# A change to a kernel

A Trainium2 kernel in Tile. Each change is traced through the code before it is run; then its result is given, and at the end why.

## The inputs

From the reference program:

~~~python
D_MODEL = 1024
BATCH = 1
SEQ = 256
DEPTH = 4
CHUNK = 64
N_MIXERS = 3
N_RET = (DEPTH + 2) // 3
N_CONV = (DEPTH + 1) // 3
N_SB = DEPTH // 3
RET_HEADS = 4
RET_DK = D_MODEL // RET_HEADS
RET_DV = 2 * D_MODEL // RET_HEADS
ROPE_BASE = 10000.0
CONV_WIDTH = 31
SB_HEADS = 16
SB_DH = D_MODEL // SB_HEADS
SB_BLOCK = 128
D_FF = 4 * D_MODEL
EPS = 1e-6
kernel_name = "hybrid_ret_conv_stickbreak_trunk"
_drawn_inputs = setup_inputs
def setup_inputs(seed: int = 0) -> dict:
    key = jax.random.key(seed)
    ks = iter(jax.random.split(key, 32))
    f32 = jnp.float32
    def nrm(shape, scale):
        return jax.random.normal(next(ks), shape, f32) * scale
    def gain(shape):
        return 1.0 + 0.02 * jax.random.normal(next(ks), shape, f32)
    D = D_MODEL
    return {
        "x": jax.random.normal(next(ks), (BATCH, SEQ, D), f32),
        "norm_mix": gain((DEPTH, D)),
        "norm_ffn": gain((DEPTH, D)),
        "ret_w_in": nrm((N_RET, D, 6 * D), D ** -0.5),
        "ret_q_norm": gain((N_RET, RET_DK)),
        "ret_k_norm": gain((N_RET, RET_DK)),
        "ret_gn_w": gain((N_RET, 2 * D)),
        "ret_gn_b": nrm((N_RET, 2 * D), 0.01),
        "ret_w_out": nrm((N_RET, 2 * D, D), (2 * D) ** -0.5),
        "conv_pw1_w": nrm((N_CONV, D, 2 * D), D ** -0.5),
        "conv_pw1_b": nrm((N_CONV, 2 * D), 0.01),
        "conv_dw_w": nrm((N_CONV, CONV_WIDTH, D), CONV_WIDTH ** -0.5),
        "conv_dw_b": nrm((N_CONV, D), 0.01),
        "conv_ln_w": gain((N_CONV, D)),
        "conv_ln_b": nrm((N_CONV, D), 0.01),
        "conv_pw2_w": nrm((N_CONV, D, D), D ** -0.5),
        "conv_pw2_b": nrm((N_CONV, D), 0.01),
        "sb_w_in": nrm((N_SB, D, 3 * D), D ** -0.5),
        "sb_q_norm": gain((N_SB, SB_DH)),
        "sb_k_norm": gain((N_SB, SB_DH)),
        "sb_w_out": nrm((N_SB, D, D), D ** -0.5),
        "ffn_w1": nrm((DEPTH, D, D_FF), D ** -0.5),
        "ffn_w2": nrm((DEPTH, D_FF, D), D_FF ** -0.5),
        "final_norm": gain((D,)),
    }
def setup_inputs(seed=0):
    import zlib
    import numpy as np
    out = dict(_drawn_inputs(seed))
    spreads = {}
    factors = {'ret_q_norm': 3.941,
     'ret_k_norm': 3.81,
     'ret_gn_w': 3.886,
     'ret_gn_b': 7.832,
     'conv_pw1_b': 8.0,
     'conv_dw_b': 5.859,
     'conv_ln_w': 5.426,
     'conv_ln_b': 8.0,
     'conv_pw2_b': 7.444,
     'sb_q_norm': 28.374,
     'sb_k_norm': 27.884,
     'final_norm': 8.431}
    for name, (base, spread) in spreads.items():
        noise = np.random.default_rng([zlib.crc32(name.encode()), seed]).standard_normal(out[name].shape)
        drawn = base * np.exp(spread * noise) if base else spread * noise
        out[name] = __import__('jax').numpy.asarray(drawn.astype(out[name].dtype))
    for name, factor in factors.items():
        out[name] = (out[name] * factor).astype(out[name].dtype)
    return out
~~~

## The kernel

This version passes the check below. Parts that the changes do not touch are left out, as marked.

~~~python
import numpy as np
from contextlib import ExitStack
import concourse.bass as bass
import concourse.tile as tile
from concourse import mybir
from concourse._compat import with_exitstack
F32 = mybir.dt.float32
F32R = mybir.dt.float32r
I32 = mybir.dt.int32
AF = mybir.ActivationFunctionType
ALU = mybir.AluOpType
AX = mybir.AxisListType
P = 128
D = 1024
S = 256
DFF = 4096
DEPTH = 4
NM = 3
RH = 4
DK = 256
DV = 512
CH = 64
CW = 31
CW0 = 25
SH = 16
DH = 64
EPS = 1e-6
DST = 6
SB_ORDER = (
# ... lines 30 to 34 left out
PET = (2, 3, 4, 5, 6, 7)
DVT = (0, 1)
NG = 8
HW = S + NG - 1
SW = P + NG // 2 - 1
HL = S + CW
RAWW = 8 * HW
MANUAL = {mybir.EngineType.DVE, mybir.EngineType.PE, mybir.EngineType.Pool, mybir.EngineType.Activation}
NEG = -1e30
OUT_ORDER = [(kb, p) for g in (0, 2) for kb in range(4) for p in (g, g + 1)]
def _b_pair(name, l, c0, nkb):
    return [(name, l, "b", kb, c0) for kb in range(nkb)]
# ... lines 47 to 86 left out
PLAN = _plan()
NUNIT = len(PLAN)
UPC = 2
NCHUNK = NUNIT // UPC
# ... lines 91 to 101 left out
        o.reshape(P, nk, nc_)[...] = blk.reshape(nk, P, nc_).transpose(1, 0, 2)
    return out
def _param_cols():
    off, cols = 0, {}
    def add(key, n):
        nonlocal off
        cols[key] = off
        off += n
# ... lines 110 to 120 left out
    add("pw2b", 8)
    add("sq", 1)
    add("sk", 1)
    return cols, off
PCOL, NPCOL = _param_cols()
NP0 = 2 * DEPTH * 8
def _pack_params(inp):
    out = np.zeros((P, NPCOL), np.float32)
    def put(key, vec):
        v = vec.reshape(-1, P).T
        out[:, PCOL[key] : PCOL[key] + v.shape[1]] = v
    put("norm_mix", inp["norm_mix"])
    put("norm_ffn", inp["norm_ffn"])
# ... lines 134 to 151 left out
    put("pw2b", inp["conv_pw2_b"][0])
    out[:DH, PCOL["sq"]] = inp["sb_q_norm"][0]
    out[DH:, PCOL["sq"]] = inp["sb_q_norm"][0]
    out[:DH, PCOL["sk"]] = inp["sb_k_norm"][0]
    out[DH:, PCOL["sk"]] = inp["sb_k_norm"][0]
    return out
def _const_cols():
    off, cols = 0, {}
    for key, n in [
        ("id", P), ("neg", P), ("U", P), ("m1", P), ("sc", 4), ("o32", 32), ("id32", 32), ("sel", 4),
        ("cos", S), ("sin", S), ("D", RH * 384),
    ]:
        cols[key] = off
        off += n
    return cols, off
CCOL, NCCOL = _const_cols()
def _consts():
    out = np.zeros((P, NCCOL), np.float32)
    def put(key, a):
        out[:, CCOL[key] : CCOL[key] + a.shape[1]] = a
    r = np.arange(P)
    put("id", np.eye(P))
# ... lines 174 to 177 left out
    put("id32", np.tile(np.eye(32), (4, 1)))
    put("sel", (r[:, None] // 32 == np.arange(4)[None, :]) / 32)
    put("sc", np.tile(np.array([[1 / 1024, 1 / 512, 1 / 256, 1 / 128]]), (P, 1)))
# ... lines 181 to 187 left out
    same = key // CH == tok // CH
# ... lines 189 to 194 left out
def v3(ap, a, b):
    return ap.rearrange("p (a b) -> p a b", a=a, b=b)
class Trunk:
    def __init__(self, ctx, tc, xT, w, prm, cst, fin, gn, out):
        self.tc, self.nc = tc, tc.nc
        self.w_d, self.out_d, self.x_d, self.fin_d, self.gn_d = w, out, xT, fin, gn
        pool = lambda name, bufs, **k: ctx.enter_context(tc.tile_pool(name=name, bufs=bufs, **k))
# ... lines 202 to 217 left out
        self.prm0 = self.cp.tile([P, NP0], F32, name="prm0", tag="prm0")
        self.prm = self.cp.tile([P, NPCOL - NP0], F32, name="prm", tag="prm")
        self.cst = self.cp.tile([P, NCCOL], F32, name="cst", tag="cst")
        self.rawt = self.raw.tile([P, RAWW], F32, name="raw0", tag="raw")
        self.raw1 = self.raw.tile([P, RAWW], F32, name="raw1", tag="raw")
        self.ones = self.tmp().bitcast(mybir.dt.bfloat16)[:, :512]
        nc.gpsimd.memset(self.ones, 1.0)
        self.warm(11)
        self.x = []
        for p in range(4):
            t = self.cp.tile([P, 512], F32, name=f"x{p}", tag=f"x{p}")
            nc.sync.dma_start(t, xT[:, p * 512 : (p + 1) * 512])
            self.x.append(t)
            if p == 0:
                nc.sync.dma_start(self.prm0, prm[:, :NP0])
            s = slice((p % 2) * 1024, (p % 2 + 1) * 1024)
            nc.sync.dma_start((self.rawt, self.raw1)[p // 2][:, s], w[p // 2][:, s])
        n = CCOL["D"]
# ... lines 236 to 239 left out
    def warm(self, n):
        ps = self.mis()
        for _ in range(n):
            self.tc.keep_in_program_order(
                self.nc.tensor.matmul(ps, self.ones[:, :P], self.ones, start=True, stop=True, skip_group_check=True)
            )
    def nm(self, s):
        self.n += 1
        return f"{s}_{self.n}"
    def c(self, key, n, o=0):
        return self.cst[:, CCOL[key] + o : CCOL[key] + o + n]
    def p(self, key, o=0, n=1):
        a = PCOL[key] + o
        return self.prm0[:, a : a + n] if a < NP0 else self.prm[:, a - NP0 : a - NP0 + n]
    def sc(self, k):
        return self.c("sc", 1, {1024: 0, 512: 1, 256: 2, 128: 3}[k])
    def acc(self):
        return self.acc_p.tile([P, 512], F32, name=self.nm("acc"), tag="acc")
    def mis(self):
        return self.mis_p.tile([P, 512], F32, name=self.nm("mis"), tag="mis")
    def bigt(self, dt=F32):
        return self.big.tile([P, 512], dt, name=self.nm("big"), tag="big")
    def tmp(self, n=512, dt=F32):
        return self.t2.tile([P, 4 * SW], dt, name=self.nm("t2"), tag="t2")[:, :n]
    def col(self, n, tag):
        return self.colp.tile([P, n], F32, name=self.nm(tag), tag=tag)
    def unit(self, key):
        return self.unit_lo(self.unit_hi(key))
    def unit_hi(self, key):
# ... lines 269 to 271 left out
        if o == 0 and self.un:
            self.rawt = self.raw1
            if self.un > UPC:
                self.rawt = self.raw.tile([P, RAWW], F32, name=self.nm("raw"), tag="raw")
# ... lines 276 to 284 left out
        hi = self.wp.tile([P, 1024], F32R, name=self.nm("wh"), tag="wh")
        lo = self.wp.tile([P, 1024], F32R, name=self.nm("wl"), tag="wl")
        n = 512 if self.un < 2 * UPC else 1024
        cuts = [slice(i, i + n) for i in range(0, 1024, n)]
        for s in cuts:
            nc.scalar.copy(hi[:, s], src[:, s])
        self.un += 1
        return hi, lo, src, cuts
    def unit_lo(self, u):
        hi, lo, src, cuts = u
        for s in cuts:
            self.nc.vector.tensor_sub(lo[:, s], src[:, s], hi[:, s])
        return hi, lo
    def unit_raw(self, key, tag, eng=None):
        n = PLAN.index(key)
        o = n % UPC * 1024
        t = self.wp.tile([P, 1024], F32, name=self.nm(tag), tag=tag)
        (eng or self.nc.sync).dma_start(t, self.w_d[n // UPC][:, o : o + 1024])
        return t
    def table(self, name):
        self.tc.keep_in_program_order(self.nc.scalar.preload_act_table_set(name))
    def split(self, src, eng="act"):
        nc = self.nc
        o = self.bigt(F32R)
        (nc.scalar.copy if eng == "act" else nc.vector.tensor_copy)(o[:, :S], src)
        nc.vector.tensor_sub(o[:, S:], src, o[:, :S])
        return o
# ... lines 312 to 326 left out
    def colsum(self, dst, src, sc, start=True, stop=True):
        return self.nc.tensor.matmul(dst, src, sc, start=start, stop=stop, skip_group_check=True)
    def bcast(self, cols, tag, bufs=2, keep=False):
        nc = self.nc
        ps = self.mis()
        for t in range(2):
            mm = nc.tensor.matmul(
                ps[:, t * P : (t + 1) * P], cols[:, t : t + 1].to_broadcast([P, P]), self.id, start=True, stop=True
            )
            if keep:
                self.tc.keep_in_program_order(mm)
        b = self.bc.tile([P, S], F32, name=self.nm(tag), tag=tag, bufs=bufs)
        nc.scalar.copy(b, ps[:, :S])
        return b
    def bcast_1(self, c, out):
        nc = self.nc
        ps = self.mis()
        nc.tensor.matmul(ps[:, :P], c.to_broadcast([P, P]), self.id, start=True, stop=True)
        nc.scalar.copy(out, ps[:, :P])
    def b2(self, b):
        return b.unsqueeze(1).to_broadcast([P, 2, S])
    def norm_begin(self):
        self.z = [None] * 8
        self.sq = None
    def norm_pair(self, p, wkey, wo, sq=True):
        nc = self.nc
        x = self.x[p]
        if wkey is not None:
            for j in range(2):
                s = slice(j * S, (j + 1) * S)
                wc = self.p(wkey, wo + 2 * p + j)
                z = self.zp.tile([P, 512], F32R, name=self.nm("z"), tag=f"z{2 * p + j}")
                nc.scalar.activation(out=z[:, :S], in_=x[:, s], func=AF.Copy, scale=wc)
                nc.vector.scalar_tensor_tensor(
                    out=z[:, S:], in0=x[:, s], scalar=wc, in1=z[:, :S], op0=ALU.mult, op1=ALU.subtract
                )
                self.z[2 * p + j] = z
        if sq:
            self.norm_sq(p)
    def norm_sq(self, p):
        nc = self.nc
        q = self.tmp()
        nc.scalar.activation(out=q, in_=self.x[p], func=AF.Square)
        if self.sq is None:
            self.sq = q
        else:
            a = self.tmp()
            (nc.vector if p == 3 and self.quick else nc.gpsimd).tensor_add(a, self.sq, q)
            self.sq = a
    def norm_r(self, halves=True):
        nc = self.nc
        sq, n = self.sq, 2
        if halves:
            sq, n = sq[:, :S], 1
            nc.gpsimd.tensor_add(sq, sq, self.sq[:, S:])
        ps = self.mis()
        for t in range(2):
            for j in range(n):
                self.colsum(ps[:, t : t + 1], sq[:, j * S + t * P : j * S + (t + 1) * P], self.sc(1024), j == 0, j == n - 1)
        m = self.col(2, "rm")
        nc.vector.tensor_scalar(out=m, in0=ps[:, :2], scalar1=EPS, scalar2=None, op0=ALU.add)
# ... lines 388 to 390 left out
    def norm_rb(self):
        nc = self.nc
        sq = self.sq[:, :S]
        nc.gpsimd.tensor_add(sq, sq, self.sq[:, S:])
        ps = self.mis()
        nc.tensor.matmul(ps[:, :S], self.c("m1", P), sq, start=True, stop=True)
        b = self.bc.tile([P, S], F32, name=self.nm("rb"), tag="rb")
        nc.vector.tensor_scalar(out=b, in0=ps[:, :S], scalar1=-1.0 / D, scalar2=EPS, op0=ALU.mult, op1=ALU.add)
        nc.vector.reciprocal(out=b, in_=b)
        return b
    def zs(self, k):
        return self.z[k]
    def mm_b(self, ps, w, acts, k0, first, last, before=None):
        nc = self.nc
        wh, wl = v3(w[0], 4, 256), v3(w[1], 4, 256)
        for kk in range(4):
            if before is not None:
                before(kk)
            a = acts(k0 + kk)
            ah, al = a[:, :S], a[:, S:]
            for m in range(2):
                o = ps[:, m * S : (m + 1) * S]
                cs = slice(m * P, (m + 1) * P)
                st = first and kk == 0 and m == 0
                en = last and kk == 3
# ... lines 416 to 419 left out
    def mm_w(self, ps, w, acts, k0, first, last, keep=False, before=None):
        nc = self.nc
        wh, wl = v3(w[0], 4, 256), v3(w[1], 4, 256)
        kw = dict(skip_group_check=True)
        for kk in range(4):
            if before is not None:
                before(k0 + kk)
            a = acts(k0 + kk)
            for m in range(2):
                cs = slice(m * P, (m + 1) * P)
                mm = nc.tensor.matmul(ps[m][:, :S], wl[:, kk, cs], a[:, :S], start=first and kk == 0, stop=False, **kw)
                if keep:
# ... lines 432 to 435 left out
    def pair_b(self, name, l, c0, acts, nkb=2):
        ps = self.acc()
        for kb in range(nkb):
            w = self.unit((name, l, "b", kb, c0))
            self.mm_b(ps, w, acts, kb * 4, kb == 0, kb == nkb - 1)
        return ps
    def pair_w(self, name, l, c0, acts, nkb=2, **keep):
        nc = self.nc
        ps = [self.acc(), self.acc()]
        for kb in range(nkb):
            w = self.unit((name, l, "b", kb, c0))
            self.mm_w(ps, w, acts, kb * 4, kb == 0, kb == nkb - 1, **keep)
        return self.sum_w(ps)
# ... lines 449 to 451 left out
        def onto(a):
            t = self.tmp()
            nc.vector.tensor_mul(v3(t, 2, S), v3(a, 2, S), self.b2(rb))
            nc.vector.tensor_add(x, x, t)
# ... lines 456 to 464 left out
    def sum_w(self, ps):
        nc = self.nc
        o = self.tmp()
        for m in range(2):
            s = slice(m * S, (m + 1) * S)
            nc.scalar.copy(o[:, s], ps[m][:, S:])
            nc.vector.tensor_add(o[:, s], ps[m][:, :S], o[:, s])
        return o
    def pairs_qk(self, name, l, c0):
        nc = self.nc
        ps = [[self.acc(), self.acc()], [self.mis(), self.mis()]]
        kw = dict(skip_group_check=True)
        for kb in range(4):
            w = self.unit((name, l, "qk", kb, c0))
            wh, wl = v3(w[0], 2, 512), v3(w[1], 2, 512)
            for kk, e in ((0, 0), (0, 1), (1, 0), (1, 1)) if kb < 3 else ((0, 0), (1, 0), (0, 1), (1, 1)):
                k = kb * 2 + kk
                z = self.zs(k)
                for m in range(2):
                    cs = slice(e * 256 + m * P, e * 256 + (m + 1) * P)
                    o = ps[e][m]
                    nc.tensor.matmul(o, wh[:, kk, cs], z, start=k == 0, stop=False, **kw)
                    nc.tensor.matmul(o[:, :S], wl[:, kk, cs], z[:, :S], start=False, stop=k == 7, **kw)
        return [self.sum_w(ps[0]), self.sum_w(ps[1])]
    def res_pairs(self, name, l, acts, nkb, group, evac, before=None):
        for g in range(4 // group):
            ps = [self.acc() for _ in range(group)]
            for kb in range(nkb):
                if before is not None:
                    before(kb)
                for p in range(group):
                    w = self.unit((name, l, "b", kb, (g * group + p) * 256))
                    self.mm_b(ps[p], w, acts, kb * 4, kb == 0, kb == nkb - 1)
                    if kb == nkb - 1:
                        evac(g * group + p, ps[p])
    def ffn(self, i, nxt):
# ... lines 501 to 503 left out
        def act(ps):
            t = self.tmp()
            if last:
                nc.vector.scalar_tensor_tensor(
                    out=v3(t, 2, S), in0=v3(ps, 2, S), scalar=0.0, in1=self.b2(rb[0]), op0=ALU.max, op1=ALU.mult
                )
            else:
                nc.scalar.activation(out=t, in_=ps, func=AF.Relu)
            s = self.tmp()
            nc.scalar.activation(out=s, in_=t, func=AF.Square)
            h.extend((self.split(s[:, :S], "dve"), self.split(s[:, S:], "dve")))
        def factor(k):
            if k == (2 if last else 0):
                rb.append(self.bcast(self.r, "rb", keep=True) if last else self.norm_rb())
                for x in held:
                    act(x)
        held = []
        for p in range(16):
# ... lines 522 to 527 left out
            if last and p == 0:
                with self.tc.high_priority():
                    self.norm_r(False)
        acts = lambda k: h[k]
# ... lines 532 to 545 left out
    def final(self, i, acts):
        nc = self.nc
        kw = dict(skip_group_check=True)
        self.table("sqrt_and_others")
        gain = [self.bigt() for _ in range(2)]
        for c in range(2):
            nc.sync.dma_start(gain[c], self.fin_d[:, c * 512 : (c + 1) * 512])
        rows = []
        f = self.cp.tile([P, 24], F32, name="fin", tag="fin")
        for c in range(2):
# ... lines 556 to 565 left out
            for kb, kk, t in steps:
                if kb not in w:
                    w[kb] = self.unit(("ffn_w2", i, "a", kb, c * 512))
                wh, wl = v3(w[kb][0], 2, 512), v3(w[kb][1], 2, 512)
                a = acts(kb * 2 + kk)
                s, sl = slice(t * P, (t + 1) * P), slice(S + t * P, S + (t + 1) * P)
                for n, (l, r) in enumerate(((a[:, s], wh), (a[:, s], wl), (a[:, sl], wh))):
                    self.tc.keep_in_program_order(nc.tensor.matmul(
                        ps[t], l, r[:, kk], start=False, stop=kb * 2 + kk == 31 and n == 2, **kw
                    ))
            if c == 0:
                for t in range(2):
                    q, g, sm = self.tmp(), self.tmp(), f[:, t : t + 1]
                    nc.scalar.activation(out=q, in_=ps[t], func=AF.Square, accum_out=sm)
                    nc.vector.tensor_mul(g, ps[t], gain[c])
                    rows.append(g)
# ... lines 582 to 585 left out
        y = []
        with self.tc.manual_schedule(engines={mybir.EngineType.DVE, mybir.EngineType.Activation}):
            for t in range(2):
                q = self.tmp()
                sm, rt, mh, yt, u = (f[:, k + t : k + t + 1] for k in (6, 8, 10, 12, 14))
                nc.scalar.activation(out=q, in_=ps[t], func=AF.Square, accum_out=sm)
                nc.scalar.activation(out=rt, in_=sm, func=AF.Sqrt, scale=1 / D, bias=f[:, 2 + t : 3 + t])
                nc.vector.tensor_scalar(
                    out=mh, in0=sm, scalar1=-0.5 / D, scalar2=f[:, 4 + t : 5 + t], op0=ALU.mult, op1=ALU.add
# ... lines 595 to 599 left out
                nc.vector.scalar_tensor_tensor(out=g, in0=ps[t], scalar=yt, in1=gain[1], op0=ALU.mult, op1=ALU.mult)
                nc.scalar.activation(out=rows[t], in_=rows[t], func=AF.Copy, scale=yt)
                r = slice(t * P, (t + 1) * P)
                nc.sync.dma_start(self.out_d[r, 512:], g)
                (nc.scalar if t else nc.sync).dma_start(self.out_d[r, :512], rows[t])
    def retention(self, j, nxt):
# ... lines 606 to 611 left out
        for h in range(RH):
            for isk in range(2):
                if j == h == 0:
                    if not isk:
                        first = self.pairs_qk("ret_w_in", j, 0)
                    ps = first[isk]
                else:
                    ps = (self.pair_w if j else self.pair_b)("ret_w_in", j, isk * D + h * DK, self.zs)
                sq = self.tmp()
                nc.scalar.activation(out=sq, in_=ps, func=AF.Square)
                g = self.tmp()
                for e in range(2):
                    s = slice(e * S, (e + 1) * S)
                    nc.scalar.activation(
                        out=g[:, s], in_=ps[:, s], func=AF.Copy, scale=self.p(("rk" if isk else "rq", j), e)
                    )
                if not isk:
                    sst.append(self.bigt())
                nc.gpsimd.tensor_add(sst[h][:, isk * S : (isk + 1) * S], sq[:, :S], sq[:, S:])
                if j == h == isk == 0:
                    for p in range(4):
                        self.norm_sq(p)
                if (h, isk) == ((0, 0) if j else (2, 0)):
                    self.norm_r()
                    ssq = self.mis()
                mc, ms = self.tmp(), self.tmp()
                nc.vector.tensor_mul(v3(mc, 2, S), v3(g, 2, S), cosb)
                nc.vector.tensor_mul(v3(ms, 2, S), v3(g, 2, S), sinb)
                o = self.bigt()
                nc.vector.tensor_sub(o[:, :S], mc[:, :S], ms[:, S:])
                nc.vector.tensor_add(o[:, S:], ms[:, :S], mc[:, S:])
                (k if isk else q).append(o)
        sr, sm = self.mis(), self.tmp()
        for h in (3, 0, 1, 2):
# ... lines 646 to 648 left out
        nc.scalar.copy(sm, sr)
        for isk in range(2):
            for t in range(2):
                o = isk * S + t * P
                self.colsum(ssq[:, t * 8 + isk * 4 : t * 8 + isk * 4 + 4], sm[:, o : o + P], self.c("sel", 4))
        m = self.col(16, "qkm")
        for t in range(2):
# ... lines 656 to 671 left out
        v, A = [], []
        for h in range(RH):
# ... lines 674 to 678 left out
            for t in range(2):
                raw, sm = self.tmp(), self.col(1, "vs")
                nc.scalar.activation(out=raw, in_=pv[t], func=AF.Copy, accum_out=sm)
                mu = self.col(1, "vm")
                nc.vector.tensor_scalar(out=mu, in0=sm, scalar1=1.0 / DV, scalar2=None, op0=ALU.mult)
                nc.vector.tensor_scalar(out=raw, in0=raw, scalar1=mu[:, 0:1], scalar2=None, op0=ALU.subtract)
                vh, vl = self.bigt(F32R), self.bigt(F32R)
                nc.scalar.copy(vh, raw)
                nc.vector.tensor_sub(vl, raw, vh)
# ... lines 688 to 699 left out
            for t, (c0, c1) in enumerate(((0, S), (S, S + P))):
# ... lines 701 to 703 left out
                )
            a1 = self.bigt(F32R)
            nc.scalar.copy(a1[:, :P], a[1])
            nc.vector.tensor_sub(a1[:, P : 2 * P], a[1], a1[:, :P])
            A.append((self.split(a[0]), a1))
        y = []
        for h in range(RH):
# ... lines 711 to 713 left out
            for t in range(2):
                ah, al = a0[:, t * P : (t + 1) * P], a0[:, S + t * P : S + (t + 1) * P]
                nc.tensor.matmul(yb[t], ah, vh, start=True, stop=False, **kw)
                nc.tensor.matmul(yb[t], ah, vl, start=False, stop=False, **kw)
                nc.tensor.matmul(yb[t], al, vh, start=False, stop=not t, **kw)
            nc.tensor.matmul(yb[1], a1[:, :P], vh1, start=False, stop=False, **kw)
            nc.tensor.matmul(yb[1], a1[:, :P], vl1, start=False, stop=False, **kw)
            nc.tensor.matmul(yb[1], a1[:, P : 2 * P], vh1, start=False, stop=True, **kw)
            m, sm = self.col(2, "vm2"), self.col(2, "vsq")
            for t in range(2):
                sq = self.tmp()
                nc.scalar.activation(out=sq, in_=yb[t], func=AF.Square, accum_out=sm[:, t : t + 1])
            fh = v3(fq, 2, 4)[:, :, h]
            nc.vector.scalar_tensor_tensor(
# ... lines 728 to 731 left out
            G = self.col(2, "G")
            nc.vector.tensor_mul(G, rs, fh)
            gn = [self.bigt() for _ in range(2)]
            for n in range(2):
                o = ((j * RH + h) * 2 + n) * DV
                nc.sync.dma_start(gn[n], self.gn_d[:, o : o + DV])
            pg = [self.acc(), self.acc()]
            for kb in range(4):
                w = self.unit(("ret_w_in", j, "a", kb, 4 * D + h * DV))
                self.mm_a(pg, w, kb)
            pt = [self.mis(), self.mis()]
            for t in range(2):
                sg, u = self.bigt(), self.tmp()
                nc.scalar.activation(out=sg, in_=pg[t], func=AF.Silu, scale=self.r[:, t : t + 1])
                nc.vector.scalar_tensor_tensor(
                    out=u, in0=yb[t], scalar=G[:, t : t + 1], in1=gn[0], op0=ALU.mult, op1=ALU.mult
# ... lines 748 to 750 left out
                for d in range(4):
                    o = (d % 2) * S + t * P
                    nc.tensor.transpose(pt[d // 2][:, o : o + P], u[:, d * P : (d + 1) * P], self.id)
            y += [self.split(pt[d // 2][:, (d % 2) * S : (d % 2 + 1) * S]) for d in range(4)]
        evac = self.out_begin(nxt)
        ps = {}
# ... lines 757 to 764 left out
    def out_begin(self, nxt, bias=None):
        nc = self.nc
        self.norm_begin()
        def evac(p, ps):
            x = self.x[p]
            if bias is None:
                nc.vector.tensor_add(x, ps, x)
            else:
                for f in range(2):
                    s = slice(f * S, (f + 1) * S)
                    xs = x[:, s].rearrange("p (a e) -> p e a", e=2)
                    nc.vector.scalar_tensor_tensor(
                        out=xs, in0=v3(ps[:, s], 2, P), scalar=self.p(bias, 2 * p + f), in1=xs, op0=ALU.add, op1=ALU.add,
                    )
            self.norm_pair(p, *nxt)
        return evac
    def out_proj(self, name, l, y, nkb, group, nxt, bias=None, before=None):
        self.res_pairs(name, l, lambda k: y[k], nkb, group, self.out_begin(nxt, bias), before)
    def mm_a(self, ps, w, kb):
        nc = self.nc
        wh, wl = v3(w[0], 2, 512), v3(w[1], 2, 512)
        for kk in range(2):
            k = kb * 2 + kk
            z = self.zs(k)
            zh, zl = z[:, :S], z[:, S:]
            for t in range(2):
                s = slice(t * P, (t + 1) * P)
                nc.tensor.matmul(ps[t], zh[:, s], wh[:, kk], start=k == 0, stop=False, skip_group_check=True)
                nc.tensor.matmul(ps[t], zh[:, s], wl[:, kk], start=False, stop=False, skip_group_check=True)
                nc.tensor.matmul(ps[t], zl[:, s], wh[:, kk], start=False, stop=k == 7, skip_group_check=True)
    def conv(self, j, nxt):
# ... lines 796 to 801 left out
        v0, v1, v2 = (self.p("dwp", f * n, n) for f in range(3))
        nc.gpsimd.tensor_sub(v2, v1, v2)
        nc.gpsimd.tensor_sub(v1, v1, v0)
        for i, d in enumerate(PET):
            strip[d] = []
            for v in (v0, v1, v2):
                o = self.bigt()
                nc.gpsimd.tensor_mul(
                    v3(o, 16, 32), self.c("id32", 32).unsqueeze(1).to_broadcast([P, 16, 32]),
                    v[:, i * 16 : (i + 1) * 16].unsqueeze(2).to_broadcast([P, 16, 32]),
                )
                strip[d].append(o)
        def spread(d0, step):
            t = self.raw.tile([P, RAWW], F32, name=self.nm("raw"), tag="raw")
            for d in range(d0, d0 + 2, step):
                rows = self.dram.tile([step, 4, 32, HL], F32, name=self.nm("hd"), tag=f"hd{step}")
# ... lines 818 to 828 left out
        def gate_in(p, pg):
            u, sg = self.tmp(), self.tmp()
            nc.vector.tensor_mul(v3(u, 2, S), v3(pg, 2, S), self.b2(rb))
            for f in range(2):
                s = slice(f * S, (f + 1) * S)
                nc.scalar.activation(out=sg[:, s], in_=u[:, s], func=AF.Sigmoid, bias=self.p("pw1b", 8 + 2 * p + f))
            return sg
        def glu(p, pa, sg):
            va = self.tmp()
            nc.vector.tensor_mul(v3(va, 2, S), v3(pa, 2, S), self.b2(rb))
            for f in range(2):
                s = slice(f * S, (f + 1) * S)
                o = self.bigt()
                nc.gpsimd.memset(o[:, :CW], 0.0)
                nc.vector.scalar_tensor_tensor(
                    out=o[:, CW : CW + S], in0=va[:, s], scalar=self.p("pw1b", 2 * p + f), in1=sg[:, s],
                    op0=ALU.add, op1=ALU.mult,
                )
                hc.append(o)
        def pairsum(d):
            hs4[d] = self.tmp(4 * SW)
            e = v3(h4[d], 4, HW)[:, :, : 2 * SW].rearrange("p j (k e) -> p j k e", e=2)
            nc.gpsimd.tensor_add(v3(hs4[d], 4, SW), e[:, :, :, 0], e[:, :, :, 1])
        def hs(h, o=0):
            return slice(o + h * P, o + (h + 1) * P)
        tap = lambda t, w: hc[t][:, w + 1 : w + 1 + S]
        byhalf = lambda a: a.rearrange("p (a e) -> p e a", e=2)
        wc = lambda t, w: self.p("dww", DVT.index(t) * CW + w)
        db = lambda t: self.p("dwb", t)
        kw = dict(skip_group_check=True)
        cc = [self.bigt() for _ in range(8)]
        halves = lambda t, n: (t[:, :n], t[:, S : S + n])
        r0, r1 = halves(self.mis(), S), halves(self.bigt(), S)
        def tap_dve(t, w, a, first):
            if first:
                nc.vector.tensor_scalar(out=a, in0=tap(t, w), scalar1=wc(t, w), scalar2=None, op0=ALU.mult)
            else:
                nc.vector.scalar_tensor_tensor(out=a, in0=tap(t, w), scalar=wc(t, w), in1=a, op0=ALU.mult, op1=ALU.add)
        def tap_pool(t, w, a, first):
            pr = a if first else self.prp.tile([P, S], F32, name=self.nm("pr"), tag="pr")
            if w:
                nc.scalar.activation(out=pr, in_=tap(t, w), func=AF.Copy, scale=wc(t, w))
            else:
                nc.scalar.activation(out=pr, in_=tap(t, w), func=AF.Identity, scale=wc(t, w), bias=db(t))
            if not first:
                nc.gpsimd.tensor_add(a, a, pr)
        pw1 = [(c + p * 256, kb) for p in range(4) for c in (D, 0) for kb in range(2)]
        w = {}
        def fetch(n):
            if n < len(pw1):
                w[n] = self.unit(("conv_pw1_w", j, "b", pw1[n][1], pw1[n][0]))
        key = lambda kb, p: ("conv_pw2_w", j, "b", kb, p * 256)
        at = [0, 0]
        def taps(n, m):
            for k, (tap_, t, r, c) in enumerate(((tap_dve, 0, r0, n), (tap_pool, 1, r1, m))):
                for x in range(at[k], min((CW0, CW)[t], at[k] + c)):
                    tap_(t, x, r[x % 2], x < 2)
                at[k] += c
        def taps_0(a, b):
            for x in range(a, b):
                tap_pool(0, x, r1[0], x == CW0)
        with self.tc.manual_schedule(engines={mybir.EngineType.PE, mybir.EngineType.DVE}):
            for n in range(4):
                fetch(n)
# ... lines 893 to 920 left out
        def taps_pe(d, f, gs=range(NG // 2)):
            if (d, 0) not in pb:
                b = self.acc()
                for i in range(3):
# ... lines 925 to 937 left out
        L = {}
        lnb, lnr = (self.bc.tile([P, S], F32, name=self.nm(k), tag=k, bufs=1) for k in ("lnb", "lnr"))
        def square(d, *h):
            s = hs(h[0]) if h else slice(0, S)
            nc.scalar.activation(out=cc[d][:, S:][:, s], in_=cc[d][:, s], func=AF.Square)
        def stats(h, *ds):
            if ("st", h) not in L:
                L["st", h] = self.mis()
            for d in ds:
                o = 32 * (d % 4)
                nc.tensor.matmul(
                    L["st", h][o : o + 32, :S], self.c("o32", 32), v3(cc[d], 2, S)[:, :, hs(h)],
                    start=d < 4, stop=d >= 4, **kw,
                )
        def stats_out(h):
            L["sm", h] = self.tmp(S)
            nc.scalar.copy(L["sm", h], L["st", h][:, :S])
            L["sc", h] = self.mis()
        def cols(h):
            for e in range(2):
                self.colsum(L["sc", h][:, e : e + 1], L["sm", h][:, hs(e)], self.sc(128), e == 0, True)
        def mean_in(h):
            L["mc", h] = self.col(1, "lnc")
            nc.vector.tensor_copy(L["mc", h], L["sc", h][:, :1])
        def mean_out(h):
            self.bcast_1(L["mc", h], lnb[:, hs(h)])
        def scale_in(h):
            mc, m2, m = L["mc", h], self.col(1, "lnm2"), self.col(1, "lnm")
            nc.vector.tensor_mul(m2, mc, mc)
            nc.vector.scalar_tensor_tensor(
                out=m, in0=L["sc", h][:, 1:2], scalar=EPS, in1=m2, op0=ALU.add, op1=ALU.subtract
            )
            L["rs", h] = self.rsqrt(m, 1, "v")
        def scale_out(h):
            self.bcast_1(L["rs", h], lnr[:, hs(h)])
        def sum_1():
            nc.gpsimd.tensor_add(v3(cc[1][:, :S], 2, P), byhalf(r1[0]), byhalf(r1[1]))
        def shift_a():
            L["ps"] = self.mis()
            for t in range(2):
                self.colsum(L["ps"][:, t : t + 1], cc[1][:, t * P : (t + 1) * P], self.sc(128))
        def shift_b():
            L["s0"] = self.col(2, "lns")
            nc.vector.tensor_copy(L["s0"], L["ps"][:, :2])
        def shift_bb():
            L["s"] = self.bcast(L["s0"], "Gb")
        def shift_c():
            nc.gpsimd.tensor_sub(cc[1][:, :S], cc[1][:, :S], L["s"])
        def fin_0(a, b):
            c = v3(cc[0][:, :S], 2, P)
            nc.vector.scalar_tensor_tensor(
                out=c, in0=byhalf(a), scalar=db(0), in1=v3(L["s"], 2, P), op0=ALU.add, op1=ALU.subtract
            )
            nc.vector.tensor_add(c, c, byhalf(b))
        def fin_1():
            c = v3(cc[0][:, :S], 2, P)
            nc.vector.tensor_add(c, c, byhalf(r1[0]))
        def fin_a(d, f, h=None):
            t, src = slice(0, S) if h is None else hs(h), pb[d, f]
            n = 2 if h is None else 1
            nc.vector.scalar_tensor_tensor(
                out=v3(cc[d][:, t], n, P), in0=src.unsqueeze(1).to_broadcast([P, n, P]), scalar=db(d),
                in1=v3(L["s"][:, t], n, P), op0=ALU.add, op1=ALU.subtract,
            )
        def fin_b(d, f, h, sq=True):
            c = cc[d][:, hs(h)]
            nc.vector.tensor_add(c, c, pb[d, f])
            if sq:
                square(d, h)
        def swish_mean(t, *ds):
            for d in ds:
                c = cc[d][:, t]
                nc.vector.tensor_sub(c, c, lnb[:, t])
        def swish(t, *ds, fn=None):
            for d in ds:
                c = cc[d][:, t]
                nc.vector.tensor_mul(c, c, lnr[:, t])
                ak = dict(in_=c, func=AF.Silu, scale=self.p("lnw", d), bias=self.p("lnb", d))
                if fn is not None:
                    nc.scalar.activation(out=fn(d), **ak)
                nc.scalar.activation(out=c, **ak)
        y = {}
        def swish_hl(*ds):
            def hi(d):
                y[d] = self.bigt(F32R)
                return y[d][:, :S]
            a = slice(0, S)
            swish(a, ds[0], fn=hi)
            for d, e in zip(ds, ds[1:] + (None,)):
                if e is not None:
                    swish(a, e, fn=hi)
                nc.vector.tensor_sub(y[d][:, S:], cc[d][:, a], y[d][:, a])
        def mm_h(p, kks, h):
            for kk in kks:
                w = v3(W[p], 4, 256)
                for m in range(2):
                    nc.tensor.matmul(
                        ps[p][:, m * S : (m + 1) * S][:, hs(h)], w[:, kk, m * P : (m + 1) * P], cc[kk][:, hs(h)],
                        start=kk == m == h == 0, stop=False, **kw,
                    )
        with self.tc.manual_schedule(engines=MANUAL):
            glu(3, pa, sg)
            spread(6, 1)
            W = []
            def fetch_w():
                p = len(W)
                W.append(self.unit_raw(key(0, p), ("wh", "wl")[p % 2], nc.scalar))
# ... lines 1045 to 1054 left out
            pairsum(4)
            pairsum(5)
            taps_0(CW0, CW0 + 4)
            shift_bb()
            taps_0(CW0 + 4, CW)
            self.table("silu_and_others")
            taps(CW, 0)
            taps_pe(2, 2)
            shift_c()
            taps_pe(4, 1)
            for d in (2, 3):
                fin_a(d, 0)
                fin_b(d, 1, 0, d == 3)
                if d == 2:
                    fin_b(d, 2, 1, False)
                    square(d)
            taps_pe(5, 1)
            square(1)
            fin_0(*r0)
            taps_pe(4, 0)
            taps_pe(5, 0)
            for d in (4, 5):
                fin_a(d, 0)
                fin_b(d, 1, 0)
                if d == 4:
                    fin_1()
                    square(0)
            fetch_w()
            pairsum(6)
            taps_pe(6, 1)
            taps_pe(6, 0)
            fin_a(6, 0)
            fin_b(6, 1, 0)
            fetch_w()
            stats(0, 0, 1, 2, 3, 4, 5)
            pairsum(7)
            taps_pe(7, 1)
            taps_pe(7, 0)
            fin_a(7, 0, 0)
            fin_b(7, 1, 0)
            fin_a(7, 0, 1)
            taps_pe(3, 2)
            fin_b(3, 2, 1)
            fetch_w()
            taps_pe(4, 2, range(2))
            stats(0, 6, 7)
            stats_out(0)
            fetch_w()
            taps_pe(4, 2, range(2, 4))
            fin_b(4, 2, 1)
            cols(0)
            mean_in(0)
            scale_in(0)
            taps_pe(5, 2)
            mean_out(0)
            taps_pe(6, 2, range(2))
            swish_mean(hs(0), 0, 1, 2, 3)
            scale_out(0)
            taps_pe(6, 2, range(2, 4))
            swish(hs(0), 0, 1, 2, 3)
            taps_pe(7, 2)
            for d in (5, 6, 7):
                fin_b(d, 2, 1)
            stats(1, 0, 1, 2, 3, 4)
            ps = [self.acc() for _ in range(4)]
            mm_h(0, range(3), 0)
            stats(1, 5, 6, 7)
            stats_out(1)
            mm_h(0, range(3, 4), 0)
            mm_h(1, range(1), 0)
            cols(1)
            mean_in(1)
            mm_h(1, range(1, 2), 0)
            mm_h(1, range(2, 3), 0)
            mean_out(1)
            W1 = [self.unit_hi(key(1, p)) for p in range(2)]
            scale_in(1)
            swish_mean(hs(1), 0, 1, 2, 3)
            mm_h(1, range(3, 4), 0)
            mm_h(2, range(2), 0)
            scale_out(1)
            mm_h(2, range(2, 4), 0)
            mm_h(3, range(4), 0)
            swish(hs(1), 0, 1, 2, 3)
            W1 = [self.unit_lo(u) for u in W1]
            for p in range(4):
                mm_h(p, range(4), 1)
            swish_mean(slice(0, S), 4, 5, 6, 7)
            swish_hl(4, 5, 6, 7)
            W1 += [self.unit(key(1, p)) for p in (2, 3)]
        evac = self.out_begin(nxt, "pw2b")
        for p in range(4):
            self.mm_b(ps[p], W1[p], lambda k: y[k], 4, False, True)
            evac(p, ps[p])
    def stick(self, j, nxt):
        nc = self.nc
        self.table("natural_log_exp_and_others")
        kw = dict(skip_group_check=True)
        Ur, m1r, idr, negr = (self.cp.tile([P, P], F32R, name=f"{k}r", tag=f"{k}r") for k in ("U", "m1", "id", "neg"))
        for t, key in ((Ur, "U"), (m1r, "m1"), (idr, "id"), (negr, "neg")):
            nc.vector.tensor_copy(t, self.c(key, P))
        G = {}
        def proj(b, kb):
            if kb == 0:
                G["p", b] = self.acc(), self.acc()
            w = self.unit(("sb_w_in", j, "qk", kb, b * 256))
            self.mm_a(G["p", b], w, kb)
        def rnorm():
            self.norm_r(False)
            G["r64"], G["rr"] = self.col(2, "r64"), self.col(4, "rr")
            nc.vector.tensor_scalar(out=G["r64"], in0=self.r2, scalar1=1.0 / DH, scalar2=None, op0=ALU.mult)
            rr = v3(G["rr"], 2, 2)
            nc.vector.tensor_scalar(out=rr[:, :, 0], in0=self.r, scalar1=DH ** -0.5, scalar2=None, op0=ALU.mult)
            nc.vector.tensor_copy(rr[:, :, 1], self.r)
        def norm(b):
            pss = G["p", b]
            m = self.col(16, "qkm")
            for t in range(2):
                sq = self.tmp()
                nc.scalar.activation(out=sq, in_=pss[t], func=AF.Square)
                ss = self.col(8, f"sbs{t}")
                nc.vector.tensor_reduce(out=ss, in_=v3(sq, 8, DH), op=ALU.add, axis=AX.X)
                nc.vector.tensor_scalar(
                    out=m[:, t * 8 : t * 8 + 8], in0=ss, scalar1=G["r64"][:, t : t + 1], scalar2=EPS,
                    op0=ALU.mult, op1=ALU.add,
                )
            rs = self.rsqrt(m, 16, "qk")
            f = self.col(16, "sbf")
            nc.vector.tensor_mul(v3(f, 4, 4), v3(rs, 4, 4), G["rr"].unsqueeze(2).to_broadcast([P, 4, 4]))
            for t in range(2):
                sc = self.tmp()
                nc.vector.tensor_mul(
                    v3(sc, 8, DH), v3(pss[t], 8, DH), f[:, t * 8 : t * 8 + 8].unsqueeze(2).to_broadcast([P, 8, DH])
                )
                G["sc", b, t] = sc
        def trans(b, isk=1):
            pt = self.mis()
            for pr in range(2):
                for t in range(2):
                    nc.tensor.transpose(
                        pt[:, pr * S + t * P : pr * S + (t + 1) * P],
                        G["sc", b, t][:, isk * S + pr * P : isk * S + (pr + 1) * P], self.id,
                    )
            G["qk"[isk], b] = self.bigt()
            nc.scalar.activation(out=G["qk"[isk], b], in_=pt, func=AF.Copy, scale=self.p(("sq", "sk")[isk]))
            if not isk:
                G["f", b] = f = self.bigt()
                nc.gpsimd.memset(f, 0.0)
                for e in range(2):
                    r = slice(e * DH, (e + 1) * DH)
                    nc.scalar.activation(
                        out=v3(f[r, e * S : (e + 1) * S], 2, P), in_=v3(pt, 2, S)[r, :, P:], func=AF.Copy,
                        scale=self.p("sq")[r],
                    )
        def logits(b):
            z2, z0, z1 = self.mis(), self.mis(), self.mis()
            zb = G["z", b] = [z0, z1, z2]
            kT, qT = G["k", b], G["q", b]
            for e in range(2):
                for pr in range(2):
                    o = (2 * e + pr) * P
                    nc.tensor.matmul(
                        zb[2][:, o : o + P], kT[:, pr * S + P : (pr + 1) * S], G["f", b][:, o : o + P],
                        start=o == 0, stop=False, **kw,
                    )
            def mask(z):
                n = z.shape[1]
                nc.tensor.matmul(z, idr, negr.unsqueeze(1).to_broadcast([P, n, P]), start=False, stop=True, **kw)
            mask(v3(zb[2], 4, P))
            for pr in range(2):
                for e in range(2):
                    r = slice(e * DH, (e + 1) * DH)
                    nc.tensor.matmul(
                        zb[e][:, pr * S : (pr + 1) * S], kT[r, pr * S : pr * S + P], qT[r, pr * S : (pr + 1) * S],
                        start=pr == 0, stop=False, **kw,
                    )
            for e in range(2):
                mask(v3(zb[e], 2, S)[:, :, :P])
        def soft(b):
            zb = G["z", b]
            for i in (2, 0, 1):
                ab, ex, ln, l = self.tmp(), self.tmp(), self.tmp(), self.tmp()
                nc.scalar.activation(out=ab, in_=zb[i], func=AF.Abs)
                nc.scalar.activation(out=ex, in_=ab, func=AF.Exp, scale=-1.0)
                nc.scalar.activation(out=ln, in_=ex, func=AF.Ln, bias=1.0)
                nc.vector.scalar_tensor_tensor(out=l, in0=zb[i], scalar=0.0, in1=ln, op0=ALU.max, op1=ALU.add)
                lh, ll = self.bigt(F32R), self.bigt(F32R)
                nc.vector.tensor_copy(lh, l)
                nc.vector.tensor_sub(ll, l, lh)
                G["l", b, i] = lh, ll
        def weights(b, i):
            zb = G["z", b]
            for x in G["l", b, i]:
                nc.tensor.matmul(zb[i], Ur, x, start=False, stop=True, **kw)
            if i < 2:
                o = v3(zb[i], 2, S)[:, :, P:]
                for x in G["l", b, 2]:
                    nc.tensor.matmul(o, m1r, v3(x[:, i * S : (i + 1) * S], 2, P), start=False, stop=True, **kw)
            G["A", b, i] = self.bigt()
            nc.scalar.activation(out=G["A", b, i], in_=zb[i], func=AF.Exp)
        def values(cb, kb):
            if kb == 0:
                G["pv", cb] = self.acc(), self.acc()
            pv = G["pv", cb]
            w = self.unit(("sb_w_in", j, "a", kb, 2 * D + cb * 512))
            self.mm_a(pv, w, kb)
            if kb == 3:
                for t in range(2):
                    G["v", cb, t] = self.bigt()
                    nc.scalar.activation(out=G["v", cb, t], in_=pv[t], func=AF.Copy, scale=self.r[:, t : t + 1])
        def mix(b):
            A = [G["A", b, i] for i in range(3)]
            yb = self.mis()
            for h in range(4):
                pr, e = divmod(h, 2)
                hd = b * 4 + h
                vs = slice((hd % 8) * DH, (hd % 8 + 1) * DH)
                o = yb[e * DH : (e + 1) * DH, pr * S : (pr + 1) * S]
                nc.tensor.matmul(
                    o, G["v", hd // 8, 0][:, vs], A[e][:, pr * S : (pr + 1) * S], start=True, stop=False, **kw
                )
                nc.tensor.matmul(
                    o[:, P:], G["v", hd // 8, 1][:, vs], A[2][:, (2 * e + pr) * P : (2 * e + pr + 1) * P], start=False, stop=True, **kw
                )
            G["y"] += [self.split(yb[:, :S]), self.split(yb[:, S:])]
        G["y"] = []
        table = {
            "p": proj, "r": rnorm, "n": norm, "u": lambda b: trans(b, 0), "t": trans, "l": logits, "s": soft, "w": weights, "v": values, "m": mix
        }
        def go(steps):
            for step in steps.split():
                table[step[0]](*(int(c) for c in step[1:]))
        def between(kb):
            if kb == 1:
                go(SB_ORDER[1])
        with self.tc.manual_schedule(engines={mybir.EngineType.PE}):
            go(SB_ORDER[0])
            self.out_proj("sb_w_out", j, G["y"], 2, 4, nxt, before=between)
    def run(self):
        self.table("silu_and_others")
        self.quick = False
        self.norm_begin()
        for p in range(4):
            self.norm_pair(p, "norm_mix", 0, False)
        for i in range(DEPTH):
            kind, j = i % NM, i // NM
            self.quick = False
            (self.retention, self.conv, self.stick)[kind](j, ("norm_ffn", i * 8))
            self.quick = (i + 1) % NM == 1
            self.ffn(i, ("norm_mix", (i + 1) * 8) if i + 1 < DEPTH else None)
@with_exitstack
def trunk_kernel(ctx: ExitStack, tc: tile.TileContext, *args):
    Trunk(ctx, tc, *args).run()
def kernel(**inputs):
    import concourse.bacc as _bacc
    from concourse.bass_utils import run_bass_kernel_spmd as _run
    inp = {k: np.asarray(a) for k, a in inputs.items()}
    xT = np.ascontiguousarray(inp["x"][0].T.reshape(8, P, S).transpose(1, 0, 2).reshape(P, 8 * S))
    arrays = {
        "in_x": xT,
        "in_w": _pack_weights(inp),
        "in_prm": _pack_params(inp),
        "in_cst": _consts(),
        "in_fin": np.ascontiguousarray(np.broadcast_to(inp["final_norm"], (P, D))),
        "in_gn": np.ascontiguousarray(
            np.broadcast_to(
                np.stack([inp["ret_gn_w"].reshape(2, RH, DV), inp["ret_gn_b"].reshape(2, RH, DV)], 2).reshape(-1),
                (P, 4 * RH * DV),
            )
        ),
    }
    nc = _bacc.Bacc("TRN2", target_bir_lowering=False, num_devices=1)
    args = [
        nc.dram_tensor(n, a.shape, mybir.dt.from_np(a.dtype), kind="ExternalInput").ap() for n, a in arrays.items()
    ]
    args.append(nc.dram_tensor("out_0", (S, D), F32, kind="ExternalOutput").ap())
    with tile.TileContext(nc, schedule_with_timeline_sim=True) as tc:
        trunk_kernel(tc, *args)
    r = _run(nc, [arrays], core_ids=[0])
    o = r.results[0]["out_0"]
    return o.reshape(1, S, D)
~~~

## The check

Each version is built for the chip and then run in the instruction-level simulator with its race detector on. The run must end, and the outputs must be finite and agree with the reference within bounds. A version can fail by a data race, a semaphore race, a deadlock, NaN or inf, wrong values, a read of memory that it has not written, or a refusal by the build. The simulator fills memory that was never written with NaN and refuses most reads of bytes that still belong to an earlier tile. Tile gives a tile its slot at its first write; tiles of one tag take their slots in the order in which the code first writes them, while other ready work may be reordered; a deadlock over slots is found when the kernel is built. The race detector takes semaphore waits and drains, with what follows from them, as order. Queue order serves between TensorE's matmuls and transposes, except in the row-tile case below; on another engine it does not order a compute instruction's write after an earlier compute instruction's read, whatever the distance. It also counts as data races, when nothing orders them, two engines on one PSUM bank and 32-partition quadrant, reads included; two matmuls from different row tiles of one tiling mode into one bank and quadrant; and two Pool instructions in which different Q7 cores both read or both write the same 16 partitions, the cores being counted from each operand's start partition. A wait on an engine's compute instruction covers its earlier compute instructions. Most reads of SBUF or PSUM bytes last written under another tensor's name are refused, padding included.

## Change 1, to the kernel above

~~~diff
--- before.py
+++ after.py
@@ -1197,39 +1197,31 @@
                     )
             G["qk"[isk], b] = self.bigt()
             nc.scalar.activation(out=G["qk"[isk], b], in_=pt, func=AF.Copy, scale=self.p(("sq", "sk")[isk]))
-            if not isk:
-                G["f", b] = f = self.bigt()
-                nc.gpsimd.memset(f, 0.0)
-                for e in range(2):
-                    r = slice(e * DH, (e + 1) * DH)
-                    nc.scalar.activation(
-                        out=v3(f[r, e * S : (e + 1) * S], 2, P), in_=v3(pt, 2, S)[r, :, P:], func=AF.Copy,
-                        scale=self.p("sq")[r],
-                    )
         def logits(b):
             z2, z0, z1 = self.mis(), self.mis(), self.mis()
             zb = G["z", b] = [z0, z1, z2]
             kT, qT = G["k", b], G["q", b]
-            for e in range(2):
-                for pr in range(2):
-                    o = (2 * e + pr) * P
-                    nc.tensor.matmul(
-                        zb[2][:, o : o + P], kT[:, pr * S + P : (pr + 1) * S], G["f", b][:, o : o + P],
-                        start=o == 0, stop=False, **kw,
-                    )
             def mask(z):
                 n = z.shape[1]
-                nc.tensor.matmul(z, idr, negr.unsqueeze(1).to_broadcast([P, n, P]), start=False, stop=True, **kw)
-            mask(v3(zb[2], 4, P))
-            for pr in range(2):
-                for e in range(2):
-                    r = slice(e * DH, (e + 1) * DH)
-                    nc.tensor.matmul(
-                        zb[e][:, pr * S : (pr + 1) * S], kT[r, pr * S : pr * S + P], qT[r, pr * S : (pr + 1) * S],
-                        start=pr == 0, stop=False, **kw,
-                    )
+                nc.tensor.matmul(z, idr, negr.unsqueeze(1).to_broadcast([P, n, P]), start=True, stop=False, **kw)
+            mask(v3(z2, 4, P))
             for e in range(2):
                 mask(v3(zb[e], 2, S)[:, :, :P])
+            def near(e, pr):
+                r, o = slice(e * DH, (e + 1) * DH), (2 * e + pr) * P
+                nc.tensor.matmul(
+                    z2[:, o : o + P], kT[r, pr * S + P : (pr + 1) * S], qT[r, pr * S + P : (pr + 1) * S],
+                    start=False, stop=False, **kw,
+                )
+            def far(e, pr):
+                r, o = slice(e * DH, (e + 1) * DH), pr * S
+                nc.tensor.matmul(
+                    zb[e][:, o : o + S], kT[r, o : o + P], qT[r, o : o + S], start=False, stop=False, **kw,
+                )
+            for f, e, pr in (
+                (near, 0, 0), (near, 0, 1), (far, 1, 0), (far, 0, 0), (far, 1, 1), (far, 0, 1), (near, 1, 0), (near, 1, 1)
+            ):
+                f(e, pr)
         def soft(b):
             zb = G["z", b]
             for i in (2, 0, 1):
@@ -1251,7 +1243,8 @@
                 for x in G["l", b, 2]:
                     nc.tensor.matmul(o, m1r, v3(x[:, i * S : (i + 1) * S], 2, P), start=False, stop=True, **kw)
             G["A", b, i] = self.bigt()
-            nc.scalar.activation(out=G["A", b, i], in_=zb[i], func=AF.Exp)
+            with self.tc.high_priority():
+                nc.scalar.activation(out=G["A", b, i], in_=zb[i], func=AF.Exp)
         def values(cb, kb):
             if kb == 0:
                 G["pv", cb] = self.acc(), self.acc()
~~~

### Trace

1. The diff, in order.
- Hunk 1a, `trans`: drops the `big` tile `G["f", b]`, its Pool `memset` and two ScalarE copies out of `pt`.
- Hunk 1b, `logits`: drops four 128-row matmuls into `z2`. `mask` becomes `start=True, stop=False` and runs first on `z2`, `z0`, `z1`, three `mis` PSUM tiles of [128, 512] fp32, one bank each. New `near` writes `z2` from 64-row slices of `kT` and `qT`. `far` writes `zb[e]` with `start=False`. The eight matmuls get a new order.
- Hunk 2, `weights`: the `Exp` of `zb[i]` moves under `tc.high_priority()`.

2. Does removing `f` lose a value or a wait? `f[r, e*256 + pr*128 ...]` held `pt[r, pr*256+128 : (pr+1)*256]` scaled by `p("sq")[r]`, with zeros in the other 64 rows. `qT` is `G["q", b]`, written whole by `activation(out=G["qk"[isk], b], in_=pt, func=AF.Copy, scale=...)` with `sq` when `isk` is 0. So `qT[r, pr*S+P : (pr+1)*S]` holds the same numbers, written under its own name before `near` reads it. The 64-row product equals the old 128-row product, whose other rows contributed zero. The waits that go are PE on Pool and PE on the two copies of `f`, which guarded `f` only. One `big` tile fewer is taken per block. `__init__` and `SB_ORDER` are left out, so slot counts cannot be formed; demand only falls.

3. Are the written-bits right for `z2`? `mask(v3(z2, 4, P))` with `start=True` covers columns 0 to 511 on 128 partitions. The Trainium skill, PSUM — Partial Sum Buffer, states that a first matmul clears the bits of its bank on the quadrants it writes and sets them on the columns it addresses. It also states that a later matmul without that flag adds where a bit is set and overwrites where it is clear. All 512 bits are set here. `near` writes at `o` = 0, 128, 256, 384 for (e, pr) = (0,0), (0,1), (1,0), (1,1), and each adds once onto the mask. The sum matches the old product-then-mask, and the column order `(2*e+pr)*P` is what `mix` and `weights` read.

4. Are they right for `z0` and `z1`? `mask(v3(zb[e], 2, S)[:, :, :P])` writes columns 0–127 and 256–383 and clears the rest of the bank's bits. `far(e, 0)` writes columns 0–255: it adds on 0–127 and overwrites 128–255. `far(e, 1)` writes 256–511: it adds on 256–383 and overwrites 384–511. Every column is written before `soft` reads the tile, and no stale data is summed. The later `Ur` and `m1r` matmuls find all bits set. By the rule of step 3 the values agree with the old ones.

5. Are the new operands legal? `near` takes `kT[r, ...]` and `qT[r, ...]`, fp32 SBUF of [64, 128], both starting at partition 0 (e=0) or 64 (e=1). The output is 128 partitions from 0, 128 columns, inside one bank. The Trainium skill, TensorE: Matmul & The Clock Gate, requires the row position to match the operands' start partition, at 0, 32, 64 or 96; both cases meet it. `idr` and `negr` are F32R SBUF tiles filled by `tensor_copy` at the top of `stick`.

6. Which row tile writes which bank, in issue order? `manual_schedule(engines={PE})` encloses these steps. For block b:
- masks: 128 rows into `z2`, `z0`, `z1`
- `near(0,0)`, `near(0,1)`: rows 0–63 into `z2`
- `far(1,0)`: rows 64–127 into `z1`
- `far(0,0)`: rows 0–63 into `z0`
- `far(1,1)`: rows 64–127 into `z1`
- `far(0,1)`: rows 0–63 into `z0`
- `near(1,0)`, `near(1,1)`: rows 64–127 into `z2`

`z0` sees only row tile 0 and `z1` only row tile 64. `z2` now receives both. Before the change it received only 128-row matmuls, because `f` was zero-padded over all 128 partitions.

7. Do the two row tiles meet in one bank and quadrant? `near(0,1)` writes `z2[:, 128:256]` and `near(1,0)` writes `z2[:, 256:384]`. Both cover partitions 0–127, all four quadrants of one 2 KiB bank, in one tiling mode of 64 rows by 128 columns. Disjoint columns do not separate them. The Trainium skill, PSUM — Partial Sum Buffer, says different row tiles may not use one bank at the same time and that software must synchronise them. The check lists this pair as a data race and withholds queue order across row tiles.

8. Does anything order the pair? Four `far` matmuls stand between them, but distance on the queue is not a wait or a drain. Tile gives two TensorE instructions queue order only. An order needs a PE wait that follows from the completion of `near(0,1)`, or an explicit drain, placed before `near(1,0)`. The candidates:
- Operands: `near(1,0)` reads `kT[64:128, 128:256]` and `qT[64:128, 128:256]`. Each tile comes from one ScalarE activation in `trans`, which depends on transposes ahead of the logits. `near(0,0)` has already waited on the same two activations.
- The `far` matmuls read those same tiles.
- Slot waits for `z0` and `z1` fall on the masks, which are the first writes and precede every `near`.
- Readers of `z2`: `soft` reads it only after all eight matmuls.

No printed line puts a wait or drain between the pair, and any wait for another engine at that point would concern work that does not depend on `near(0,*)`. The pairs `near(0,pr)` against `near(1,pr')` are unordered in the first block's `logits` and again in every later block.

9. Is `high_priority` on the `Exp` a risk? The call is the one used in `ffn`. It changes when ScalarE takes the `Exp`, while Tile still derives its wait on the `Ur` and `m1r` matmuls from the access to `zb[i]`. `G["A", b, i]` is still first written in code order among `big` tiles. PE's order across steps is unchanged and fewer `big` slots are held, so no new cycle over slots appears in the printed lines.

10. Weighing. Steps 2 to 5 close: the bytes read are written, the bits give the right sums, and the operands are legal, so the build should accept the kernel. Step 9 shows no deadlock. Steps 6 to 8 give a fault that holds on every schedule: matmuls from row tiles 0 and 64 write `z2`'s bank on the same quadrants with only queue order between them. It is met in layer 2, at `near(1,0)` of the first `logits`, before any output is compared. The forecast is a data race, a PSUM bank conflict across row tiles.

Verdict before the run: it fails with a data race (chance of passing: 12 in 100).

### Result

The version failed with a data race.

~~~text
PsumBankConflict: PSUM bank conflict (core 0): PE WRITE(mis_1320_7409) and the earlier PE WRITE(mis_1320_7409) both use PSUM bank 5, partitions 0-31, and nothing orders them: the earlier instruction is PE instruction #4261 and engine PE is only synchronized with PE instructions through #4244. PSUM collision: two Tensor Engine matmuls from different row tiles (stationary operands at SBUF partitions 0 and 64, tiling mode 64x128) write the same PSUM bank quadrant (partitions 0-127 and 0-127) without ordering. The PE array runs different row tiles of one tiling mode concurrently; on trn2 this is NRT error 1004 (PSUM_COLLISION) at 4 or more fp32 columns per matmul and silently wrong sums at 1-2 columns.
Prior Instruction I-7416 :  PE Matmult out=[dt.float32@mis_1320_7409_set+128:[[512, 128], [1, 128]]] in=[dt.float32@big_1302_7353_set+384:[[512, 64], [1, 128]], dt.float32@big_1304_7360_set+384:[[512, 64], [1, 128]]] start_tensor_calc=False stop_tensor_calc=False tile_size=(64, 128) tile_position=(0, 0) 
Current Instruction I-7421 :  PE Matmult out=[dt.float32@mis_1320_7409_set+256:[[512, 128], [1, 128]]] in=[dt.float32@big_1302_7353_set+32896:[[512, 64], [1, 128]], dt.float32@big_1304_7360_set+32896:[[512, 64], [1, 128]]] start_tensor_calc=False stop_tensor_calc=False tile_size=(64, 128) tile_position=(64, 0) 
Current Instruction Traceback:
  File
~~~

## Trying a fix

Steps 7 and 8 found it: I-7416 is `near(0, 1)`, I-7421 `near(1, 0)`, row tiles 0 and 64 on bank 5. PE is synchronized only through #4244, short of #4261. A completion wait between them is needed; a DVE read straddling both outputs supplies it without another bank.

~~~diff
--- before.py
+++ after.py
@@ -1223,4 +1223,6 @@
             ):
                 f(e, pr)
+                if f is near and e == 0 and pr == 1:
+                    nc.vector.tensor_copy(self.col(2, "lns"), z2[:, 2 * P - 1 : 2 * P + 1])
         def soft(b):
             zb = G["z", b]
~~~

Column 255 makes DVE wait for `near(0, 1)`, which covers `near(0, 0)`; column 256 makes `near(1, 0)` wait for DVE, and `near(1, 1)` follows. The mask has written column 256. The `lns` tag is idle after `conv`, so no new tag, space or PSUM bank is taken. Remaining risks are removal of the unread copy and a slot cycle hidden behind the race; both look unlikely. Chance of passing: 85 in 100.

The patched version passed the check.

The run confirms that the DVE read of columns 255 and 256 orders the pair; the patched version was not run on a chip. It cures the fault and keeps all of change 1. It gives up overlap of `near(1, *)` with `near(0, *)` and adds a copy whose result nobody reads. "A completion wait between them is needed" is too strong: one row tile per bank would also do. A slot cycle could not have been hidden behind the race: a deadlock over slots is found when the kernel is built, and change 1 had passed the build. That `lns` is idle after `conv` is seen in the printed lines only, and the buffer count of its pool is on left-out lines of `__init__`.

## Why change 1 failed

The rule that decides comes from the message and from the PSUM page cited in step 7: different row tiles may not write one bank at once, and software must synchronise them. In the kernel before the change, `G["f", b]` protected `z2`: being zero outside each head's 64 rows, it let the products use all 128 rows, so one row tile wrote that bank.

On a chip, the same page gives error 1004 for such overlapping writes at 4 or more fp32 columns, and these have 128. Whether they overlap with four matmuls between them is not run, and nothing guarantees that they do not.

The trace in hindsight. The forecast was right, and steps 6 to 8 decided it. Steps 2 and 9 rested for slots on left-out lines of `__init__` and on `SB_ORDER`. Step 2's list of the waits that go is short: ScalarE's wait on the Pool `memset` before the copies into `f` goes too, and it guarded `f` only. The failing run reached the simulator, so the build accepted the operands of step 5 and found no slot deadlock, as step 9 expected. The patched version keeps the removal of `f`, the mask-first `start=True` form, the 64-row matmuls and `high_priority`, and its pass supports steps 2 to 5 and 9 in the simulator only.

To carry over. When a change makes matmuls use slices of fewer than all 128 rows, list the row tile and output bank of each matmul, and check that no bank and quadrant receives two row tiles of one tiling mode without a wait or drain that orders them. For the race detector, other matmuls placed between the two on the queue, without such a wait, give no such order.
